# A change to a kernel

A Trainium2 kernel in Tile. Each change is traced through the code before it is run; then its result is given, and at the end why.

## The inputs

From the reference program:

~~~python
D_MODEL = 1024
BATCH = 1
SEQ = 1024
DEPTH = 1
DEC_BATCH = 8
DEC_SEQ = 4
PAST_LEN = 1024
PAGE_SIZE = 128
HEAD_DIM = 64
N_HEADS = D_MODEL // HEAD_DIM
CONV_HEADS = N_HEADS // 4
CONV_DIM = CONV_HEADS * HEAD_DIM
ATTN_HEADS = N_HEADS - CONV_HEADS
ATTN_DIM = ATTN_HEADS * HEAD_DIM
DIL_PAIRS = ((128, 1), (512, 4), (2048, 16))
N_DIL = len(DIL_PAIRS)
GROUP_HEADS = ATTN_HEADS // N_DIL
CONV_WIDTH = 3
N_BUCKETS = 32
MAX_DISTANCE = 2048
D_FF = ((8 * D_MODEL + 3 * 256 - 1) // (3 * 256)) * 256
PROJ_DIM = 3 * CONV_DIM + 3 * ATTN_DIM
EPS = 1e-6
NEG_INF = -1e30
ATTN_SCALE = HEAD_DIM ** -0.5
kernel_name = "hymba_conv_dilated_swa_adaln_step"
_first_inputs = setup_inputs
_narrow_inputs = setup_inputs
~~~

The reference program's inputs, by name, type and shape:

~~~text
x_prompt: float32 [1, 1024, 1024]
x_sample: float32 [8, 4, 1024]
state_conv: float32 [1, 8, 2, 256]
cache_kv1: float32 [1, 8, 128, 2, 4, 64]
cache_kv2: float32 [1, 8, 512, 2, 4, 64]
cache_kv3: float32 [1, 8, 1024, 2, 4, 64]
c_prompt: float32 [1, 1024]
c_sample: float32 [8, 1024]
w_ada: float32 [1, 1024, 6144]
b_ada: float32 [1, 6144]
norm1_g: float32 [1, 1024]
norm2_g: float32 [1, 1024]
w_in: float32 [1, 1024, 3072]
conv_w: float32 [1, 3, 256]
gn_conv: float32 [1, 256]
gn_attn: float32 [1, 768]
w_out: float32 [1, 1024, 1024]
w_gate: float32 [1, 1024, 2816]
w_up: float32 [1, 1024, 2816]
w_down: float32 [1, 2816, 1024]
rel_bias: float32 [32, 12]
final_g: float32 [1024]
~~~

## The kernel

This version passes the check below. Parts that the changes do not touch are left out, as marked.

~~~python
from contextlib import ExitStack, contextmanager, nullcontext
import numpy as np
import concourse.bass as bass
import concourse.tile as tile
from concourse import mybir
from concourse.masks import make_identity
from concourse._compat import with_exitstack
F32 = mybir.dt.float32
F32R = mybir.dt.float32r
AF = mybir.ActivationFunctionType
ALU = mybir.AluOpType
AX = mybir.AxisListType
DRAM = bass.MemoryType.DRAM
PSUM = bass.MemoryType.PSUM
P = 128
D = 1024
KT = 8
SEQ = 1024
NB = 8
NT = 4
NS = NB * NT
T = SEQ + NS
DFF = 2816
EPS = 1e-6
NEG = -1e30
BIG = 3e38
DIL = (1, 4, 16)
LBUF = (128, 512, 1024)
NSTRIP = 383
TBS = ((0, 384), (384, 384), (768, 288))
NSUB = T // 2
NQ = NSUB // 2
FH = DFF // P // 2
OBS = ((0, 272), (272, 256), (528, 272), (800, 256))
CHUNKS = ((0, 3), (3, 3), (6, 3), (9, 2))
def bcast(ap, dim, n):
    dims = [list(x) for x in ap.ap]
    dims.insert(dim, [0, n])
    return bass.AP(tensor=ap.tensor, offset=ap.offset, ap=dims)
def dram_ap(t, offset, dims):
    return bass.AP(tensor=t.tensor, offset=t.offset + offset, ap=[list(x) for x in dims])
def flip(x, d, m0, n):
    a = x[:, 0:1]
    return bass.AP(tensor=a.tensor, offset=a.offset + SEQ // d - 1 - m0,
                   ap=[list(a.ap[0]), [-1, n], [SEQ // d, d]])
# ... lines 46 to 55 left out
):
# ... lines 57 to 60 left out
    cp = ctx.enter_context(tc.tile_pool(name="cp", bufs=1))
    wp = ctx.enter_context(tc.tile_pool(name="wp", bufs=2))
    sm = ctx.enter_context(tc.tile_pool(name="sm", bufs=2))
    ua = ctx.enter_context(tc.tile_pool(name="ua", bufs=16, reuse_waits="tile"))
    dr = ctx.enter_context(tc.tile_pool(name="dr", bufs=1, space=DRAM))
    pp = ctx.enter_context(tc.tile_pool(name="pp", bufs=2, space=PSUM))
    cnt = [0]
    def nm(s):
        cnt[0] += 1
        return f"{s}_{cnt[0]}"
    def ps(tag):
        bufs = {"mm": 2, "s": 3, "pt": 2, "o": 1}[tag]
        return pp.tile([P, 512], F32, tag=tag, bufs=bufs, name=nm("ps" + tag))
    def act(out, in_, func=AF.Copy, **kw):
        return nc.scalar.activation(out, in_, func, **kw)
    nc.scalar.preload_act_table_set("natural_log_exp_and_others")
    ident = cp.tile([P, P], F32, name="ident")
    make_identity(nc, ident)
    ones = cp.tile([P, P], F32, name="ones")
    nc.vector.memset(ones, 1.0)
    epst = cp.tile([P, 1], F32, name="epst")
    nc.vector.memset(epst, EPS)
    xT_d = dr.tile([P, KT, T], F32, name="xT_d")
    a_d = dr.tile([P, 2, FH, T], F32, name="a_d")
    strip_d = dr.tile([12, NSTRIP], F32, name="strip_d")
    st_d = dr.tile([3, 64, P], F32, name="st_d")
    wgt_d = dr.tile([3, 32, P], F32, name="wgt_d")
    qs_d = dr.tile([3, NS, 256], F32, name="qs_d")
    def rstd_from(ss_ap, n, out_ap):
        act(out_ap, ss_ap, AF.Ln, bias=epst[:ss_ap.shape[0]], scale=1.0 / n)
        return act(out_ap, out_ap, AF.Exp, scale=-0.5)
    def in_order(after):
        return nullcontext() if after is None else tc.issue_after(after.ins)
    last_w = [None, None]
    pre_done = [None]
    def load_raw(src, nk):
        raw = wp.tile([P, T], F32, tag="raw", bufs=3, name=nm("raw"))[:, :D].rearrange("p (k c) -> p k c", c=P)
        with in_order(last_w[1]):
            last_w[0] = nc.sync.dma_start(raw[:, :nk], src)
        return raw
    def split_high(raw, nk):
        wh = wp.tile([P, KT, P], F32R, tag="wh", bufs=2, name=nm("wh"))
        wl = wp.tile([P, KT, P], F32R, tag="wl", bufs=2, name=nm("wl"))
        act(wh[:, :nk], raw[:, :nk])
        return wh, wl
    def split_raw(raw, nk):
        wh, wl = split_high(raw, nk)
        with in_order(pre_done[0]):
            nc.vector.tensor_sub(wl[:, :nk], raw[:, :nk], wh[:, :nk].bitcast(F32))
        return wh, wl
    def load_w(src, nk):
        with tc.high_priority():
            return split_raw(load_raw(src, nk), nk)
    @contextmanager
    def program_order():
        bb = nc.cur_bb.bb
        n0 = len(bb.instructions)
        yield
        prev = {}
        for i in list(bb.instructions)[n0:]:
            if i.engine in (nc.tensor.engine, nc.vector.engine, nc.scalar.engine, nc.gpsimd.engine):
                if i.engine in prev:
                    tc.add_manual_dep(i, prev[i.engine], mybir.DependencyInfo(
                        mybir.DependencyClass.NoSync, mybir.DependencyReason.DATA), reason="program order")
                prev[i.engine] = i.name
    def mm3(out, wh, wl, pairs, order=None):
        n = len(pairs)
        for i, (h, l) in enumerate(pairs):
            k = order[i] if order else i
            nc.tensor.matmul(out, wh[:, k], h, start=(i == 0), stop=False)
            nc.tensor.matmul(out, wh[:, k], l, start=False, stop=False)
            last = nc.tensor.matmul(out, wl[:, k], h, start=False, stop=(i == n - 1))
        return last
    def unit(pool, name, shape=(P, T), dt=F32):
        return pool.tile(list(shape), dt, tag="u", name=nm(name))
    sv = cp.tile([P, 78], F32, name="sv")
    SV_N1, SV_N2, SV_GC, SV_GA, SV_CW = 48, 56, 64, 66, 72
    modt = cp.tile([P, 6, KT, 9], F32, name="modt")
    amod = cp.tile([P, 2, KT, 9], F32, name="amod")
    cT = cp.tile([P, KT, 32], F32, name="cT")
    rel97 = cp.tile([97, 12], F32, name="rel97")
    hm = cp.tile([P, 4], F32, name="hm")
    w_ada_v = w_ada[0].rearrange("(k p) (w c) -> p k w c", p=P, w=6)
    def ada_finish(psa, dests, fill=None):
        sb = sm.tile([P, P], F32, tag="adasb", bufs=1, name=nm("adasb"))
# ... lines 146 to 148 left out
        pt = ps("pt")
        last = nc.tensor.transpose(pt[:, :P], sb, ident)
# ... lines 151 to 157 left out
    def ada_rest():
        todo = [(w, k) for w in range(2, 6) for k in range(KT)]
        raws = []
        def load():
            if len(raws) < len(todo):
                w, k = todo[len(raws)]
                raw = ring()
                nc.sync.dma_start(raw[:, :D], w_ada_v[:, k, w])
                raws.append(raw)
# ... lines 167 to 169 left out
        for s, (w, k) in enumerate(todo):
# ... lines 171 to 176 left out
            if k == KT - 1:
                sb = sm.tile([P, 384], F32, tag="tmp", bufs=4, name=nm("adasb"))
                nc.vector.tensor_copy(sb[:, :256], psa[:, :256])
                pt = ps("pt")
# ... lines 181 to 191 left out
    def spread(queue, ticks, steps):
        plan[queue] = [ticks, steps]
    def tick(queue):
        ticks, steps = plan[queue]
        n = -(-steps // ticks) if ticks > 0 else 0
        plan[queue] = [ticks - 1, steps - n]
        advance(queue, n)
    def advance(queue, n):
        while n > 0 and queues[queue]:
            try:
                next(queues[queue][0])
                n -= 1
            except StopIteration:
                queues[queue].pop(0)
    def scale_mod(i, k, n):
        g0 = (SV_N1, SV_N2)[i]
        for kk in range(k, k + n):
            nc.vector.tensor_scalar(amod[:, i, kk], modt[:, 1 + 3 * i, kk], 1.0, sv[:, g0 + kk:g0 + kk + 1],
                                    op0=ALU.add, op1=ALU.mult)
    def modulate(tb, x, o, rb):
        t0, n = OBS[tb]
        n_p = min(n, SEQ - t0)
        for k in range(0, KT, 4):
            c = x[:, k:k + 4, o:o + n]
            nc.vector.tensor_mul(c, c, bcast(rb[:, :n], 1, 4))
            for i in range(k, k + 4):
                c = x[:, i, o:o + n_p]
                act(c, c, AF.Identity, scale=amod[:, 1, i, 0:1], bias=modt[:, 3, i, 0:1])
        if n_p < n:
            tv = x[:, :, o + n_p:o + n]
            t4 = tv.rearrange("p k (b t) -> p k b t", t=NT)
            nc.gpsimd.tensor_mul(t4, t4, bcast(amod[:, 1, :, 1:9], 3, NT))
            nc.gpsimd.tensor_add(t4, t4, bcast(modt[:, 3, :, 1:9], 3, NT))
    w_in_v = w_in[0].rearrange("(k p) c -> p k c", p=P)
    h_hi = [unit(ua, "hh", dt=F32R) for _ in range(KT)]
    h_lo = [unit(ua, "hl", dt=F32R) for _ in range(KT)]
    xp = tc.alloc_tile_pool(name="xp", bufs=1, reuse_waits="tile")
    xT = xp.tile([P, KT, T], F32, name="xT")
    with tc.tile_pool(name="sp", bufs=1) as sp, program_order():
        wa = {}
        def load_ada(q):
            for kk in range(4):
                t = sp.tile([P, 2, 2, 256], F32, tag="xn", bufs=11, name=nm("wa"))
                for i in range(2):
                    last_w[1] = nc.sync.dma_start(t[:, i], w_ada_v[:, 2 * kk + i, 0:2, 256 * q:256 * q + 256])
                wa[q, kk] = t
        ss = sp.tile([P, 9], F32, name="ss")
        nc.vector.memset(ss, 1.0)
        rs = sp.tile([P, 9], F32, name="rs")
        nc.vector.memset(cT, 0.0)
        x_rows = []
        def load_x(t):
            n = rows_of(t)
            xn = sp.tile([P, D], F32, tag="xn", bufs=11, name=nm("xn"))
            nc.sync.dma_start(xn[:n], x_prompt[0, P * t:P * t + P] if t < 8 else
                              x_sample.rearrange("b t f -> (b t) f"))
            x_rows.append(xn)
        def rows_of(t):
            return P if t < 8 else NS
        def x_square(t):
            n = rows_of(t)
            xn = x_rows[t]
            junk = sp.tile([P, D], F32, tag="junk", bufs=3, name=nm("junk"))
            if t in (1, 3, 4):
                nc.vector.tensor_tensor_reduce(junk[:n], xn[:n], xn[:n], scale=1.0, scalar=0.0, op0=ALU.mult,
                                               op1=ALU.add, accum_out=ss[:n, t:t + 1])
            else:
                act(junk[:n], xn[:n], AF.Square, accum_out=ss[:n, t:t + 1])
# ... lines 260 to 263 left out
                pt = ps(("pt", "mm", "s")[(2 * t + kh) % 3] if t < 6 else ("mm", "s")[kh] if t == 6 else "pt")
# ... lines 265 to 273 left out
        def x_diag(tb):
            a = 3 * tb
            rstd_from(ss[:, a:a + 3], D, rs[:, a:a + 3])
            out = []
            for t in range(a, a + 3):
                n = rows_of(t)
                dg = sm.tile([P, 384], F32, tag="tmp", bufs=4, name=nm("dg"))[:, :P]
                nc.vector.tensor_scalar(dg[:n, :n], ident[:n, :n], rs[:n, t:t + 1], None, op0=ALU.mult)
                out.append(dg)
            return out
        def keep_warm(out, n):
            for _ in range(n):
                nc.tensor.matmul(out[:, :P], ones, ones, start=True, stop=True)
        def x_rstd(tb, dgs):
            pr = ps("o")
            keep_warm(pr, (6, 4, 2)[tb])
            for i, dg in enumerate(dgs):
                n = rows_of(3 * tb + i)
                nc.tensor.matmul(pr[:, P * i:P * i + n], ones[:n], dg[:n, :n], start=True, stop=True)
            rb = sm.tile([P, 384], F32, tag="acc", bufs=3, name=nm("rb"))
            nc.vector.tensor_copy(rb[:, :TBS[tb][1]], pr[:, :TBS[tb][1]])
            return rb
        c9 = sp.tile([9, D], F32, tag="junk", bufs=3, name="c9")
        nc.scalar.dma_start(c9[0:1], c_prompt)
        nc.scalar.dma_start(c9[1:9], c_sample)
        svr = sm.tile([P, 384], F32, tag="tmp", bufs=4, name="svr")[:78, :P]
# ... lines 300 to 303 left out
        def silu_c():
            pc = ps("pt")
            for k in range(KT):
                nc.tensor.transpose(pc[:, 9 * k:9 * k + 9], c9[:, P * k:P * k + P], ident[:9, :9])
            cs = sm.tile([P, 2, 72], F32, tag="adasb", bufs=1, name="cs")
            act(cs[:, 0], pc[:, :72], AF.Exp, scale=-1.0)
            nc.vector.tensor_scalar(cs[:, 0], cs[:, 0], 1.0, None, op0=ALU.add)
            nc.vector.reciprocal(cs[:, 1], cs[:, 0])
            nc.vector.tensor_mul(cT[:, :, 0:9], pc[:, :72].rearrange("p (k b) -> p k b", b=9),
                                 cs[:, 1].rearrange("p (k b) -> p k b", b=9))
        def vectors():
            psv = ps("pt")
            nc.tensor.transpose(psv[:, :78], svr, ident[:78, :78])
            nc.vector.tensor_copy(sv, psv[:, :78])
# ... lines 318 to 332 left out
        oh = sp.tile([P, D], F32, tag="xn", bufs=11, name="oh")
# ... lines 334 to 337 left out
        def bias_strips():
            pst = ps("pt")
            nc.tensor.matmul(pst[:12, :NSTRIP], rel97, oh[:97, :NSTRIP], start=True, stop=True)
            so = sm.tile([P, 384], F32, tag="tmp", bufs=4, name="so")
            nc.vector.tensor_copy(so[:12, :NSTRIP], pst[:12, :NSTRIP])
            nc.sync.dma_start(strip_d, so[:12, :NSTRIP])
        pw = ps("o")
        for _ in range(8):
            nc.tensor.matmul(pw[:, :P], ones, ones, start=True, stop=True)
        pre_ps = {}
        def ada_products(q):
            psa = ps("o")
            if q == 0:
                keep_warm(psa, 3)
            for k in range(KT):
                for j in range(4):
                    nc.tensor.matmul(psa[32 * j:32 * j + 32, :P], cT[:, k, :],
                                     wa[q, k // 2][:, k % 2, j // 2, P * (j % 2):P * (j % 2) + P],
                                     start=(k == 0), stop=(k == KT - 1), tile_position=(0, 32 * j))
            return psa
        xh = {}
        def x_norm(q, tbs=range(3)):
            for tb in tbs:
                t0, n = TBS[tb]
                t = sp.tile([P, D], F32, tag="junk", bufs=3, name=nm("xh"))
                for i in range(2):
                    xh[tb, 2 * q + i] = t[:, 384 * i:384 * i + n]
                    nc.gpsimd.tensor_mul(t[:, 384 * i:384 * i + n], xT[:, 2 * q + i, t0:t0 + n], rbs[tb][:, :n])
        def mod_finish(q, psa, fill=None):
            ada_finish(psa, [(0, 0, 2 * q, 2), (2, 1, 2 * q, 2)], fill)
            scale_mod(0, 2 * q, 2)
        def high(tb, k):
# ... lines 370 to 373 left out
            tmp = sm.tile([P, 384], F32, tag="tmp", bufs=4, name=nm("tmp"))
# ... lines 375 to 390 left out
            return tmp
        def low(tb, k, tmp):
            t0, n = TBS[tb]
            n_p = min(n, SEQ - t0)
            hi, lo = h_hi[k][:, t0:t0 + n], h_lo[k][:, t0:t0 + n]
            if k < 2:
                nc.vector.scalar_tensor_tensor(lo[:, :n_p], tmp[:, :n_p], modt[:, 0, k, 0:1],
                                               hi[:, :n_p].bitcast(F32), op0=ALU.add, op1=ALU.subtract)
            else:
                eng = nc.gpsimd if tb == 2 else nc.vector
                eng.tensor_sub(lo, tmp[:, :n], hi.bitcast(F32))
        def norm1_split(q, psa):
            mod_finish(q, psa)
            todo = []
            for tb in range(3):
                for k in range(2 * q, 2 * q + 2):
                    todo.append((tb, k, high(tb, k)))
                    if len(todo) > 2:
                        low(*todo.pop(0))
            for x in todo:
                low(*x)
            if q < 3:
                x_norm(q + 1)
# ... lines 414 to 446 left out
        t0 = [high(0, k) for k in range(2)]
# ... lines 448 to 464 left out
        xs_n = sm.tile([P, 384], F32, tag="tmp", bufs=4, name="xs_n")[:, :2 * NS].rearrange("p (k t) -> p k t", k=2)
# ... lines 466 to 495 left out
    ub = ctx.enter_context(tc.tile_pool(name="ub", bufs=10, side="right", reuse_waits="tile"))
    def ring():
        return unit(ub, "ring")
    def w_in_tile(m):
        return load_w(w_in_v[:, :, P * m:P * m + P], KT)
    def project(m, evac):
        last = None
        if m not in w_pre:
            wh, wl = w_in_tile(m)
        for tb, (t0, n) in enumerate(TBS):
# ... lines 506 to 518 left out
    stt = [cp.tile([P, 2, 32], F32, name=f"stt{g}") for g in range(3)]
    sstat = cp.tile([P, 3, 2], F32, name="sstat")
    osamp = [cp.tile([P, 64], F32, name=f"os{g}") for g in range(3)]
    def proj_res(m, d, scale, eng):
        x = ring()
        mlen = SEQ // d
# ... lines 525 to 542 left out
    def natural(x, blks, tag, bufs):
        o = ap_.tile([P, 8, P], F32, tag=tag, bufs=bufs, name=nm(tag))
        for i in range(0, len(blks), 4):
            sub = blks[i:i + 4]
            pt = ps("pt")
            for j, b in enumerate(sub):
                nc.tensor.transpose(pt[:, P * j:P * j + P], x[:, P * b:P * b + P], ident)
            act(o[:, i:i + len(sub)], pt[:, :P * len(sub)].rearrange("p (j f) -> p j f", f=P))
        return o
# ... lines 552 to 566 left out
    def prompt_pair(g, pair, q, k, vn, bias):
        for b in range(8):
# ... lines 569 to 581 left out
            pt_ = ap_.tile([P, 2, 256], F32, tag="p", bufs=2, name=nm("p"))
# ... lines 583 to 590 left out
            tps = ps("pt")
# ... lines 592 to 595 left out
            ptt = ap_.tile([P, 2, 2, P], F32, tag="ptt", bufs=2, name=nm("ptt"))
# ... lines 597 to 607 left out
    def load_bias(g, pair):
        bias = ap_.tile([P, 2, 256], F32, tag="bias", bufs=2, name=nm("bias"))
        h0 = (4 * g + 2 * pair) * NSTRIP
        if g < 2:
            nc.sync.dma_start(bias, dram_ap(strip_d, h0, [[1, P], [NSTRIP, 2], [1, 256]]))
        else:
            nc.vector.memset(bias[:, :, :P], NEG)
            for rr in range(2):
                nc.sync.dma_start(bias[64 * rr:64 * rr + 64, :, 64 * rr:64 * rr + 64],
                                  dram_ap(strip_d, h0 + 192, [[1, 64], [NSTRIP, 2], [1, 64]]))
        return bias
    def sample_new(g, qs, ks, vs):
        lb = LBUF[g]
        nat = {}
        for name, pair_t in (("q", qs), ("k", ks), ("v", vs)):
            pt = ps("pt")
            for j in range(2):
                nc.tensor.transpose(pt[:NS, P * j:P * j + P], pair_t[j][:, SEQ:T], ident)
            nt = ap2.tile([NS, 256], F32, tag="nat" + name, bufs=1, name=nm("nat" + name))
# ... lines 627 to 637 left out
        sn = ap2.tile([NS, NT, NB, 4], F32, tag="sn", bufs=1, name=nm("sn"))
# ... lines 639 to 643 left out
    def n_steps(g):
        return NB // 2 if g == 2 else NB
    def cache_rows(g, b, which, th):
# ... lines 647 to 649 left out
        t = ap2.tile([P, 2, 256], F32, tag="kc", bufs=4, name=nm("kc"))
# ... lines 651 to 659 left out
    def query_rows(g, b, th):
        qb = ap2.tile([P, 2, 256], F32, tag="qb", bufs=4, name=nm("qb"))
        parts = ((2 * b, 0, 64), (2 * b + 1, 64, 64)) if g == 2 else ((b, 0, P),)
        for i, p0, n in parts:
            t0 = NT * i + 2 * th
            nc.sync.dma_start(qb[p0:p0 + n], bcast(qs_d[g, t0:t0 + 2].rearrange("t c -> (t c)"), 0, n)
                              .rearrange("p (t c) -> p t c", t=2))
        return qb
    def sample_scores(g, vnew, sn):
        st = ap2.tile([P, NT, NB, 4], F32, tag="st", bufs=1, name=nm("st"))
        red = st
        if g == 2:
            red = ap2.tile([P, NT, NB // 2, 4], F32, tag="red", bufs=1, name=nm("red"))
# ... lines 673 to 675 left out
        def load():
            if len(rows) < len(steps):
                b, th = steps[len(rows)]
                kc = rows[-1][0] if g == 0 and th else cache_rows(g, b, 0, th)
                rows.append((kc, query_rows(g, b, th)))
# ... lines 681 to 692 left out
    def sample_soft(g, vnew, sn, st, red):
        ni = 64 if g == 2 else P
        psc = ps("s")
        if g == 2:
            half = ap2.tile([P, 64], F32, tag="half", bufs=1, name="half")
# ... lines 698 to 705 left out
        pr_ = ap2.tile([P, 160], F32, tag="prs", bufs=1, name=nm("prs"))
        nc.vector.tensor_tensor_reduce(pr_, psc[:, :160], bss[g], scale=-1.0, scalar=BIG, op0=ALU.add, op1=ALU.min,
                                       accum_out=sstat[:, g, 0:1])
        act(pr_, pr_, AF.Exp, scale=-1.0, bias=sstat[:, g, 0:1], accum_out=sstat[:, g, 1:2])
        if g == 2:
            nc.vector.tensor_copy(pr_[:, 64:P], pr_[:, :64])
        ptp = ps("pt")
# ... lines 713 to 716 left out
        for th in range(2):
            z = ap2.tile([P, 2, nb, 32], F32, tag="qb", bufs=4, name=nm("ptz"))
# ... lines 719 to 727 left out
        pnw = ap2.tile([NS, P], F32, tag="pnw", bufs=1, name=nm("pnw"))
        nc.vector.tensor_copy(pnw, ptp[:NS, P:2 * P])
        def v_rows(b):
            if b < nb:
                v0 = cache_rows(g, b, 1, 0)
                return v0, v0 if g == 0 else cache_rows(g, b, 1, 1)
# ... lines 734 to 739 left out
        for b in range(nb):
# ... lines 741 to 747 left out
            if b + 1 == nb:
                om = ap2.tile([P, 4, 64], F32, tag="kc", bufs=4, name=nm("om"))
# ... lines 750 to 752 left out
    def stats_out(g):
        pt = ps("pt")
        nc.tensor.transpose(pt[:64, :P], stt[g].rearrange("p s c -> p (s c)"), ident)
        sb = ap2.tile([64, P], F32, tag="natk", bufs=1, name=nm("stsb"))
# ... lines 757 to 767 left out
    def sample_bias():
        mask = ap2.tile([P, 2, NS], F32, tag="half", bufs=1, name="smask")
        nc.sync.dma_start(mask, c_blk.rearrange("k (g s) -> k g s", g=2))
        for g in range(3):
            h0 = 4 * g * NSTRIP
            new = ap2.tile([P, NT], F32, tag="sbn", bufs=3, name=nm("sbn"))
# ... lines 774 to 788 left out
    bss = [cp.tile([P, 160], F32, name=f"bs{g}") for g in range(3)]
    yt = []
    for g in range(3):
        d = DIL[g]
        bias = None
        qs, ks, vs = [], [], []
        kblk = ([7], [1, 3, 5, 7], list(range(8)))[g]
        for j in range(2):
# ... lines 797 to 806 left out
            if xp is not None:
# ... lines 808 to 812 left out
                ap_ = tc.alloc_tile_pool(name="ap", bufs=1, reuse_waits="tile")
                ap2 = tc.alloc_tile_pool(name="ap2", bufs=1, side="right", reuse_waits="tile")
# ... lines 815 to 829 left out
    mg = ap_.tile([32, 3, 2, P], F32, tag="vn", bufs=3, name="mg")
# ... lines 831 to 837 left out
    mt = ap_.tile([32, 8, P], F32, tag="vn", bufs=3, name="mt")
    def like(ap, g):
        return ap.rearrange("p (m r) -> p m r", r=DIL[g])
# ... lines 841 to 854 left out
    for g in range(3):
        d = DIL[g]
        for j in range(2):
            wb = ap_.tile([P, SEQ], F32, tag="vn", bufs=3, name=nm("wb"))
# ... lines 859 to 864 left out
    scr = sm.tile([P, 384], F32, tag="tmp", bufs=4, name="scr")[:16, :256]
    nc.sync.dma_start(scr, state_conv[0].rearrange("b t c -> (b t) c"))
    cst = ap2.tile([P, 2, 18], F32, name="cst")
    conv = []
    def conv_in(j):
        u = ring()
        z = ring()
        us = sm.tile([P, NB, 6], F32, tag="us", bufs=2, name=nm("us"))
        zs = sm.tile([P, NB, NT], F32, tag="zs", bufs=2, name=nm("zs"))
        pt = ps("pt")
        nc.tensor.transpose(pt[:, :16], scr[:, P * j:P * j + P], ident[:16, :16])
        nc.vector.tensor_copy(us[:, :, 0:2], pt[:, :16].rearrange("p (b t) -> p b t", t=2))
        def ev_c(tb, t0, n, o):
            act(u[:, t0:t0 + n], o[:, :n])
        def ev_x(tb, t0, n, o):
            nc.vector.tensor_mul(u[:, t0:t0 + n], u[:, t0:t0 + n], o[:, :n])
        project(2 + j, ev_c)
        last = project(4 + j, ev_x)
        with tc.high_priority():
            nc.vector.tensor_copy(us[:, :, 2:6], u[:, SEQ:T].rearrange("p (b t) -> p b t", t=NT))
            nc.vector.tensor_copy(cst[:, j, 0:2], u[:, SEQ - 2:SEQ])
            nc.vector.tensor_copy(cst[:, j, 2:18].rearrange("p (b t) -> p b t", t=2), us[:, :, 4:6])
            cw = [sv[:, SV_CW + 2 * w + j:SV_CW + 2 * w + j + 1] for w in range(3)]
            nc.vector.tensor_scalar(z[:, :SEQ], u[:, :SEQ], cw[2], None, op0=ALU.mult)
            for w, s in ((1, 1), (0, 2)):
                nc.vector.scalar_tensor_tensor(z[:, s:SEQ], u[:, :SEQ - s], cw[w], z[:, s:SEQ],
                                               op0=ALU.mult, op1=ALU.add)
            nc.vector.tensor_scalar(zs, us[:, :, 2:6], cw[2], None, op0=ALU.mult)
            for w in (1, 0):
                nc.vector.scalar_tensor_tensor(zs, us[:, :, w:w + NT], cw[w], zs, op0=ALU.mult, op1=ALU.add)
            nc.vector.tensor_copy(z[:, SEQ:T], zs.rearrange("p b t -> p (b t)"))
        conv.append(z)
        return last
    def conv_gate(j):
        z = conv[j]
        def ev_b(tb, t0, n, o):
            nc.vector.tensor_mul(z[:, t0:t0 + n], z[:, t0:t0 + n], o[:, :n])
        return project(j, ev_b)
# ... lines 903 to 905 left out
    pt = ps("pt")
    for j in range(2):
        nc.tensor.transpose(pt[:18, P * j:P * j + P], cst[:, j], ident)
    cso = ap2.tile([18, 256], F32, tag="natk", name="cso")
# ... lines 910 to 912 left out
    def segments(tb, d):
        t0, n = OBS[tb]
        if d is None:
            return [(slice(0, n), lambda x: x[:, :n], lambda x: x)]
        if d == 0:
            return [(slice(0, n), lambda x: x[:, t0:t0 + n], lambda x: x)]
        n_p = min(n, SEQ - t0)
        out = [(slice(0, n_p), lambda x: flip(x, d, t0 // d, n_p // d), lambda x: x.rearrange("p (m r) -> p m r", r=d))]
        if n_p < n:
            out.append((slice(n_p, n), lambda x: x[:, SEQ:T], lambda x: x))
        return out
    def squares(srcs, tb, eng):
        n = OBS[tb][1]
        acc = sm.tile([P, 384], F32, tag="acc", bufs=3, name=nm("acc"))
        for i, (s, d) in enumerate(srcs):
            t = acc if i == 0 else sm.tile([P, 384], F32, tag="tmp", bufs=4, name=nm("sq"))
            for sl, src, dst in segments(tb, d):
                act(dst(t[:, sl]), src(s), AF.Square)
            if i:
                eng.tensor_add(acc[:, :n], acc[:, :n], t[:, :n])
        return acc
    last_rstd = [None]
    def rstd_rows(acc, tb, n_feat, tag, after=None, bank="o"):
        n = OBS[tb][1]
        p = ps(bank)
        with in_order(after):
            nc.tensor.matmul(p[:, :n], ones, acc[:, :n], start=True, stop=True)
        out = sm.tile([P, 384], F32, tag=tag, bufs=1, name=nm(tag))
        last_rstd[0] = rstd_from(p[:, :n], n_feat, out[:, :n])
        return out
    feats = [(c, 0) for c in conv] + [(y, DIL[i // 2]) for i, y in enumerate(yt)]
    acc_y = squares(feats[2:], 0, nc.vector)
    rb_y = rstd_rows(acc_y, 0, 768, "rbb1", after_gate, "pt")
    conv_gate(1)
    m_hi = [[unit(ua, "mh", (P, 2, NSUB), F32R) for _ in range(4)] for _ in range(2)]
    m_lo = [[unit(ua, "ml", (P, 2, NSUB), F32R) for _ in range(4)] for _ in range(2)]
    def m_cols(x, tb, k):
        t0, n = OBS[tb]
        o = t0 - NSUB * (tb // 2)
        return x[tb // 2][k // 2][:, k % 2, o:o + n]
    def mixed(tb, ks, rbb):
        n = OBS[tb][1]
        for k in ks:
            gcol = SV_GC + k
            x, d = feats[k]
            hi = m_cols(m_hi, tb, k)
            t = sm.tile([P, 384], F32, tag="tmp", bufs=4, name=nm("mx"))
            for sl, src, dst in segments(tb, d):
                nc.vector.scalar_tensor_tensor(dst(t[:, sl]), src(x), sv[:, gcol:gcol + 1], dst(rbb[:, sl]),
                                               op0=ALU.mult, op1=ALU.mult)
            act(hi, t[:, :n])
            eng = nc.gpsimd if k % 4 else nc.vector
            eng.tensor_sub(m_cols(m_lo, tb, k), t[:, :n], hi.bitcast(F32))
# ... lines 966 to 968 left out
    def psb():
        rot[0] += 1
        return ps(("mm", "s")[rot[0] % 2])
    def add_gated(w, m, t0, n, x, o):
        n_p = min(n, SEQ - t0)
        nc.vector.scalar_tensor_tensor(x[:, :n_p], o[:, :n_p], modt[:, w, m, 0:1], x[:, :n_p],
                                       op0=ALU.mult, op1=ALU.add)
        if n_p < n:
            tmp = sm.tile([P, NB, NT], F32, tag="gs", bufs=2, name=nm("gs"))
            nc.vector.tensor_mul(tmp, o[:, n_p:n].rearrange("p (b t) -> p b t", t=NT),
                                 bcast(modt[:, w, m, 1:9], 2, NT))
            nc.vector.tensor_add(x[:, n_p:n], x[:, n_p:n], tmp.rearrange("p b t -> p (b t)"))
    def new_x2(pool, s):
        t = pool.tile([P, KT, NSUB], F32, name=f"x2_{s}")
        nc.sync.dma_start(t, xT_d[:, :, NSUB * s:NSUB * s + NSUB])
        return t
    def sample_merge():
        sg = cp.tile([P, 8], F32, name="sg")
        nc.vector.tensor_reduce(sg[:, 0:1], sstat[:, :, 0], op=ALU.min, axis=AX.X)
        act(sg[:, 1:4], sstat[:, :, 0], AF.Exp, scale=-1.0, bias=sg[:, 0:1])
        nc.vector.tensor_mul(sg[:, 4:7], sg[:, 1:4], sstat[:, :, 1])
        nc.vector.tensor_reduce(sg[:, 7:8], sg[:, 4:7], op=ALU.add, axis=AX.X)
        nc.vector.reciprocal(sg[:, 7:8], sg[:, 7:8])
        nc.vector.tensor_scalar(sg[:, 1:4], sg[:, 1:4], sg[:, 7:8], None, op0=ALU.mult)
        for g in range(3):
            od = ap2.tile([P, 2, 64], F32, tag="od", bufs=1, name=nm("od"))
            for i in range(2):
                nc.vector.tensor_scalar(od[:, i], osamp[g], sg[:, 1 + g:2 + g], None, op0=ALU.mult)
            pso = ps("pt")
            nc.tensor.transpose(pso[:, :P], od.rearrange("p i e -> p (i e)"), ident)
            for j in range(2):
                for h in range(2):
                    pr = slice(64 * h, 64 * h + 64)
                    nc.vector.tensor_copy(
                        yt[2 * g + j][pr, SEQ:T].rearrange("p (b t) -> p b t", t=NT),
                        pso[pr, :P].rearrange("p (t b h) -> p b t h", t=NT, b=NB)[:, :, :, 2 * j + h])
    mixed(0, range(2, KT), rb_y)
    mixed(0, range(2), rstd_rows(squares(feats[:2], 0, nc.vector), 0, 256, "rbb0", None, "pt"))
    ap_.release()
    xa = tc.alloc_tile_pool(name="xa", bufs=1, reuse_waits="tile")
    x2 = [new_x2(xa, 0), None]
    def out_product(w, m, tb):
        t0, n = OBS[tb]
        o = psb()
        last = mm3(o[:, :n], *w, [(m_cols(m_hi, tb, k), m_cols(m_lo, tb, k)) for k in order], order)
        with tc.high_priority():
            add_gated(2, m, t0, n, x2[tb // 2][:, m, t0 % NSUB:t0 % NSUB + n], o)
        return last
    def w_out_tile(m):
        return load_w(w_out_v[:, :, P * m:P * m + P], KT)
    def norm2_squares(tb, eng):
        t0, n = OBS[tb]
        o = t0 % NSUB
        acc = squares([(x2[tb // 2][:, k, o:o + n], None) for k in range(KT)], tb, eng)
        nc.scalar.dma_start(xT_d[:, :, t0:t0 + n], x2[tb // 2][:, :, o:o + n])
        return acc
    def norm2(tb, acc, after):
        modulate(tb, x2[tb // 2], OBS[tb][0] % NSUB, rstd_rows(acc, tb, D, "rbb1", after))
    def mixed_rest(tb, acc, after):
        mixed(tb, range(2, KT), rstd_rows(acc[0], tb, 768, "rbb1", after))
        mixed(tb, range(2), rstd_rows(acc[1], tb, 256, "rbb0", after))
    def mixed_squares(tb):
        return squares(feats[2:], tb, nc.gpsimd), squares(feats[:2], tb, nc.gpsimd)
    xs = [[], []]
    w1 = None
    def combos(s, pools, tp, bufs, eng):
        h = x2[s]
        b = [[h[:, 4 * i:4 * i + 4, NQ * j:NQ * j + NQ] for j in range(2)] for i in range(2)]
        t1, t2 = [tp.tile([P, T], F32, tag="raw", bufs=bufs, name=nm("tt")).rearrange("p (k t) -> p k t", k=4)
                  for _ in range(2)]
        def split(src):
            pool = pools.pop(0)
            hi, lo = [pool.tile([P, 4, NQ], F32R, tag="u", bufs=2, name=nm(x)) if pool is w1 else
                      unit(pool, x, (P, 4, NQ), F32R) for x in ("xh", "xl")]
            act(hi, src)
            nc.vector.tensor_sub(lo, src, hi.bitcast(F32))
            xs[s].append((hi, lo))
        split(b[0][0])
        split(b[1][0])
        eng.tensor_sub(t1, b[0][1], b[0][0])
        eng.tensor_sub(t2, b[1][1], t1)
        split(t2)
        eng.tensor_sub(t2, b[1][0], t2)
        split(t1)
        eng.tensor_sub(t1, b[1][1], b[0][1])
        split(t1)
        split(b[1][1])
        split(t2)
    acc_m = mixed_squares(1)
    w_o = [w_out_tile(m) for m in range(2)]
    last = out_product(w_o[0], 0, 0)
    mixed_rest(1, acc_m, last)
    out_product(w_o[1], 1, 0)
    acc_m = mixed_squares(2)
    out_product(w_o[0], 0, 1)
    last = out_product(w_o[1], 1, 1)
    mixed_rest(2, acc_m, last)
    for m in range(2, KT):
        w_o = w_out_tile(m)
        out_product(w_o, m, 0)
        last = out_product(w_o, m, 1)
        if m == 3:
            sample_merge()
            acc_m = mixed_squares(3)
        if m == 5:
            mixed_rest(3, acc_m, last)
    acc_2 = [norm2_squares(0, nc.gpsimd), norm2_squares(1, nc.vector)]
    ap2.release()
    sw = tc.alloc_tile_pool(name="sw", bufs=1, side="right", reuse_waits="tile")
    xb = tc.alloc_tile_pool(name="xb", bufs=1, side="right", reuse_waits="tile")
    x2[1] = new_x2(xb, 1)
    for m in range(KT):
        w_o = w_out_tile(m)
        out_product(w_o, m, 2)
        last = out_product(w_o, m, 3)
        if m < 2:
            norm2(m, acc_2[m], last)
    xt = tc.alloc_tile_pool(name="xt", bufs=1, reuse_waits="tile")
    combos(0, [ua] * 4 + [ub] * 3, xt, 2, nc.gpsimd)
    acc_2 = [norm2_squares(2, nc.gpsimd), norm2_squares(3, nc.vector)]
    xt.release()
    xa.release()
    w3 = tc.alloc_tile_pool(name="w3", bufs=1, reuse_waits="tile")
    w1 = tc.alloc_tile_pool(name="w1", bufs=1, reuse_waits="tile")
# ... lines 1093 to 1098 left out
    for g in range(3):
        lb = LBUF[g]
        for b in range(NB):
            src = caches[g][0, b].rearrange("l w h e -> (l w h e)")[NT * 512:]
            dst = o_kvs[g][0, b].rearrange("l w h e -> (l w h e)")[:(lb - NT) * 512]
            copies.append((dst.rearrange("(a c) -> a c", a=16), src.rearrange("(a c) -> a c", a=16)))
    def weight_units(w, f):
        with tc.high_priority():
            r1 = load_raw(w[:, :, P * f:P * f + P], KT)
            r2 = w3.tile([P, T], F32, tag="raw", bufs=3, name=nm("raw"))[:, :D].rearrange("p (k c) -> p k c", c=P)
            last_w[0] = nc.sync.dma_start(r2, w[:, :, P * (f + FH):P * (f + FH) + P])
            s1 = sw.tile([P, 4, P], F32, tag="sw", bufs=2, name=nm("sw"))
        def pair(p, q):
            wh = wp.tile([P, KT, P], F32R, tag="wh", bufs=2, name=nm("wh"))
            wl = wp.tile([P, KT, P], F32R, tag="wl", bufs=2, name=nm("wl"))
            for i, x in enumerate((p, q)):
                if x is not None:
                    h = wh[:, 4 * i:4 * i + 4]
                    act(h, x)
                    nc.vector.tensor_sub(wl[:, 4 * i:4 * i + 4], x, h.bitcast(F32))
            return [(wh, wl, 0), (wh, wl, 4)]
# ... lines 1120 to 1138 left out
    def block_product(w, f, lanes, sgs, up, hook=None):
        units = weight_units(w, f)
        banks = [[ps("s") for _ in lanes], [ps("pt") for _ in lanes], [ps("mm") for _ in lanes]]
        keep = {}
        def put(i, row, quarter, bank, other):
            o = banks[bank][i][:, :NQ]
            c = sgs[i][:, row, NQ * quarter:NQ * quarter + NQ]
            if up:
                if other is not None:
                    nc.vector.tensor_add(other, o, other)
                nc.vector.tensor_mul(c, c, o if other is None else other)
            else:
                if other is not None:
                    nc.vector.tensor_add(c, o, other)
                if hook:
                    held.append((c, o if other is None else c))
                else:
                    silu[0] = act(c, o if other is None else c, AF.Silu)
        def hold(i, name, bank):
            if name == "p1":
                t = w1.tile([P, NQ], F32, tag="p1", bufs=2, name=nm("p1"))
            else:
                t = sm.tile([P, 384], F32, tag="tmp", bufs=4, name=nm(name))[:, :NQ]
            act(t, banks[bank][i][:, :NQ])
            keep[i, name] = t
        started = set()
        for step, bank in enumerate((0, 1, 0, 2, 0, 2, 0)):
            wh, wl, k0 = next(units)
            for i, s in enumerate(lanes):
# ... lines 1168 to 1176 left out
                with tc.high_priority():
                    if step == 0:
                        hold(i, "p1", 0)
                    elif step == 1:
                        put(i, 0, 0, 1, keep[i, "p1"])
                    elif step == 2:
                        hold(i, "u2", 0)
                    elif step == 3:
                        hold(i, "p5", 2)
                    elif step == 4:
                        put(i, 1, 1, 0, keep[i, "p5"])
                    elif step == 5:
                        put(i, 0, 1, 2, keep[i, "u2"])
                    else:
                        put(i, 1, 0, 0, None)
            if hook and step == 5:
                hook(last)
        with tc.high_priority():
            for c, o in held:
# ... lines 1196 to 1198 left out
        for _ in range(2):
# ... lines 1200 to 1203 left out
    def ffn_pair(f, lanes, pool, bufs, hook=None):
        sgs = [pool.tile([P, 2, NSUB], F32, tag="sg", bufs=bufs, name=nm("sg")) for _ in lanes]
        block_product(w_g_v, f, lanes, sgs, False, hook)
        block_product(w_u_v, f, lanes, sgs, True)
        for s, sg in zip(lanes, sgs):
            nc.scalar.dma_start(a_d[:, :, f, NSUB * s:NSUB * s + NSUB], sg)
    def norm2_rest(last):
        norm2(2, acc_2[0], last)
        norm2(3, acc_2[1], last)
    ffn_pair(0, [0], w1, 1, norm2_rest)
    combos(1, [ua] * 4 + [ub] * 2 + [w1], w3, 3, nc.vector)
    xb.release()
    w2 = tc.alloc_tile_pool(name="w2", bufs=1, side="right", reuse_waits="tile")
    for f in range(1, FH):
        ffn_pair(f, [0, 1], w2, 4)
        if f == 4:
            ffn_pair(0, [1], w2, 4)
    w1.release()
    w3.release()
    w2.release()
    sw.release()
    d1 = ctx.enter_context(tc.tile_pool(name="d1", bufs=1, reuse_waits="tile"))
    d2 = ctx.enter_context(tc.tile_pool(name="d2", bufs=1, side="right", reuse_waits="tile"))
    x2m = []
    def final_rows(t, fg):
# ... lines 1229 to 1232 left out
        st2 = sm.tile([P, 4], F32, tag="st2", bufs=2, name=nm("st2"))
        yo = d2.tile([P, D], F32, tag="yo", bufs=2, name=nm("yo"))
        for i in range(2):
            act(yo[:n, 512 * i:512 * i + 512], pa[i][:n], AF.Square, accum_out=st2[:n, i:i + 1])
        nc.vector.tensor_add(st2[:n, 2:3], st2[:n, 0:1], st2[:n, 1:2])
        rstd_from(st2[:n, 2:3], D, st2[:n, 3:4])
        for i in range(2):
            nc.vector.scalar_tensor_tensor(yo[:n, 512 * i:512 * i + 512], pa[i][:n], st2[:n, 3:4],
                                           fg[:n, 512 * i:512 * i + 512], op0=ALU.mult, op1=ALU.mult)
        nc.sync.dma_start(y_prompt[0, P * t:P * t + P] if t < 8 else y_sample.rearrange("b t f -> (b t) f"), yo[:n])
    a_pools = [ua] * 12 + [ua] * 4 + [ub] * 8 + [ub] * 2 + [ua] * 10 + [ua] * 2 + [ub] * 6
    def load_a(f0, nf):
        out = []
        for f in range(f0, f0 + nf):
            for i in range(2):
                raw = wp.tile([P, T], F32, tag="raw", bufs=3, name=nm("a"))
                nc.sync.dma_start(raw, a_d[:, i, f])
                ah = unit(a_pools.pop(0), "ah", dt=F32R)
                al = unit(a_pools.pop(0), "al", dt=F32R)
                with tc.high_priority():
                    act(ah, raw)
                    nc.vector.tensor_sub(al, raw, ah.bitcast(F32))
                out.append((i, f - f0, ah, al))
        return out
    def load_down(f0, nf, m):
        with tc.high_priority():
            raw = wp.tile([P, T], F32, tag="raw", bufs=3, name=nm("raw"))
            r = raw[:, :D].rearrange("p (k c) -> p k c", c=P)
            for i in range(2):
                nc.sync.dma_start(r[:, nf * i:nf * i + nf], w_d_v[:, i, f0:f0 + nf, P * m:P * m + P])
            return split_raw(r, 2 * nf)
    def down(w, a, nf, m, t0, n):
        o = psb()
        for j, (i, f, ah, al) in enumerate(a):
            wh, wl = w[0][:, nf * i + f], w[1][:, nf * i + f]
            nc.tensor.matmul(o[:, :n], wh, ah[:, t0:t0 + n], start=(j == 0), stop=False)
            nc.tensor.matmul(o[:, :n], wh, al[:, t0:t0 + n], start=False, stop=False)
            nc.tensor.matmul(o[:, :n], wl, ah[:, t0:t0 + n], start=False, stop=(j == 2 * nf - 1))
        add_gated(5, m, t0, n, x2m[m][:, t0:t0 + n], o)
    a = load_a(*CHUNKS[0])
    for m in range(KT):
        x = (d1 if m < 7 else d2).tile([P, T], F32, tag="x2", bufs=7 if m < 7 else 1, name=nm("x2"))
        nc.sync.dma_start(x, xT_d[:, m])
        x2m.append(x)
    for c, (f0, nf) in enumerate(CHUNKS):
        if f0 + nf < FH:
            for m in range(KT):
                w = load_down(f0, nf, m)
                for t0, n in TBS:
                    down(w, a, nf, m, t0, n)
            a = load_a(*CHUNKS[c + 1])
            continue
        with in_order(silu[0]):
            nc.scalar.preload_act_table_set("natural_log_exp_and_others")
        fg = d2.tile([P, D], F32, name="fg")
        nc.scalar.dma_start(fg, bcast(final_g, 0, P))
        for tb, (t0, n) in enumerate(TBS):
            for m in range(KT):
                down(load_down(f0, nf, m), a, nf, m, t0, n)
            for t in range(3 * tb, 3 * tb + 3):
                final_rows(t, fg)
def _buckets(dist):
    dist = np.asarray(dist, np.int32)
    large = 16 + (np.log(np.maximum(dist, 1).astype(np.float32) / 16)
                  / np.log(2048 / 16) * 16).astype(np.int32)
    large = np.minimum(large, 31)
    return np.where(dist < 16, dist, large).astype(np.int32)
# ... lines 1300 to 1316 left out
_INS = ["x_prompt", "x_sample", "state_conv", "cache_kv1", "cache_kv2", "cache_kv3", "c_prompt", "c_sample",
        "w_ada", "b_ada", "norm1_g", "norm2_g", "w_in", "conv_w", "gn_conv", "gn_attn", "w_out",
        "w_gate", "w_up", "w_down", "rel_bias", "final_g"]
_CONSTS = ["c_onehot", "c_ohs", "c_sel", "c_blk", "c_hm"]
_OUTS = [(1, 1024, 1024), (8, 4, 1024), (1, 1, 2, 256), (1, 1, 128, 2, 4, 64), (1, 1, 512, 2, 4, 64),
         (1, 1, 1024, 2, 4, 64), (1, 8, 2, 256), (1, 8, 128, 2, 4, 64), (1, 8, 512, 2, 4, 64),
         (1, 8, 1024, 2, 4, 64)]
def kernel(**inputs):
# ... lines 1325 to 1330 left out
    for name in _INS + _CONSTS:
        a = np.ascontiguousarray(data[name])
        arrays[f"in_{name}_dram"] = a
        args.append(nc.dram_tensor(f"in_{name}_dram", a.shape, mybir.dt.from_np(a.dtype), kind="ExternalInput").ap())
    for i, shape in enumerate(_OUTS):
        args.append(nc.dram_tensor(f"out_{i}_dram", shape, F32, kind="ExternalOutput").ap())
# ... lines 1337 to 1341 left out
~~~

## The check

Each version is built for the chip and then run in the instruction-level simulator with its race detector on. The run must end, and the outputs must be finite and agree with the reference within bounds. A version can fail by a data race, a semaphore race, a deadlock, NaN or inf, wrong values, a read of memory that it has not written, or a refusal by the build. The simulator fills memory that was never written with NaN and refuses most reads of bytes that still belong to an earlier tile. Tile gives a tile its slot at its first write; tiles of one tag take their slots in the order in which the code first writes them, while other ready work may be reordered; a deadlock over slots is found when the kernel is built.

## Change 1, to the kernel above

~~~diff
--- before.py
+++ after.py
@@ -81,7 +81,7 @@
     epst = cp.tile([P, 1], F32, name="epst")
     nc.vector.memset(epst, EPS)
     xT_d = dr.tile([P, KT, T], F32, name="xT_d")
-    a_d = dr.tile([P, 2, FH, T], F32, name="a_d")
+    a_d = [dr.tile([P, 2, n, T], F32, name=f"a_d{i}") for i, (_, n) in enumerate(CHUNKS)]
     strip_d = dr.tile([12, NSTRIP], F32, name="strip_d")
     st_d = dr.tile([3, 64, P], F32, name="st_d")
     wgt_d = dr.tile([3, 32, P], F32, name="wgt_d")
@@ -216,7 +216,10 @@
             nc.vector.tensor_mul(c, c, bcast(rb[:, :n], 1, 4))
             for i in range(k, k + 4):
                 c = x[:, i, o:o + n_p]
-                act(c, c, AF.Identity, scale=amod[:, 1, i, 0:1], bias=modt[:, 3, i, 0:1])
+                if i % 4 == 3 and tb > 1:
+                    nc.vector.tensor_scalar(c, c, amod[:, 1, i, 0:1], modt[:, 3, i, 0:1], op0=ALU.mult, op1=ALU.add)
+                else:
+                    act(c, c, AF.Identity, scale=amod[:, 1, i, 0:1], bias=modt[:, 3, i, 0:1])
         if n_p < n:
             tv = x[:, :, o + n_p:o + n]
             t4 = tv.rearrange("p k (b t) -> p k b t", t=NT)
@@ -943,6 +946,7 @@
     feats = [(c, 0) for c in conv] + [(y, DIL[i // 2]) for i, y in enumerate(yt)]
     acc_y = squares(feats[2:], 0, nc.vector)
     rb_y = rstd_rows(acc_y, 0, 768, "rbb1", after_gate, "pt")
+    acc_m = squares(feats[2:], 1, nc.gpsimd)
     conv_gate(1)
     m_hi = [[unit(ua, "mh", (P, 2, NSUB), F32R) for _ in range(4)] for _ in range(2)]
     m_lo = [[unit(ua, "ml", (P, 2, NSUB), F32R) for _ in range(4)] for _ in range(2)]
@@ -1016,14 +1020,23 @@
         return last
     def w_out_tile(m):
         return load_w(w_out_v[:, :, P * m:P * m + P], KT)
-    def norm2_squares(tb, eng):
+    acc_x = {}
+    def norm2_square(tb, m, eng):
         t0, n = OBS[tb]
         o = t0 % NSUB
-        acc = squares([(x2[tb // 2][:, k, o:o + n], None) for k in range(KT)], tb, eng)
-        nc.scalar.dma_start(xT_d[:, :, t0:t0 + n], x2[tb // 2][:, :, o:o + n])
-        return acc
-    def norm2(tb, acc, after):
-        modulate(tb, x2[tb // 2], OBS[tb][0] % NSUB, rstd_rows(acc, tb, D, "rbb1", after))
+        if m == 0:
+            acc_x[tb] = sm.tile([P, 272], F32, tag="acx", bufs=2, name=nm("acx"))
+        a = acc_x[tb][:, :n]
+        t = a if m == 0 else sm.tile([P, 384], F32, tag="tmp", bufs=4, name=nm("sq"))[:, :n]
+        act(t, x2[tb // 2][:, m, o:o + n], AF.Square)
+        if m:
+            eng.tensor_add(a, a, t)
+        if m == KT - 1:
+            nc.scalar.dma_start(xT_d[:, :, t0:t0 + n], x2[tb // 2][:, :, o:o + n])
+    def norm2_rstd(tb, after, tag, bank):
+        return rstd_rows(acc_x[tb], tb, D, tag, after, bank)
+    def norm2(tb, rb):
+        modulate(tb, x2[tb // 2], OBS[tb][0] % NSUB, rb)
     def mixed_rest(tb, acc, after):
         mixed(tb, range(2, KT), rstd_rows(acc[0], tb, 768, "rbb1", after))
         mixed(tb, range(2), rstd_rows(acc[1], tb, 256, "rbb0", after))
@@ -1031,7 +1044,7 @@
         return squares(feats[2:], tb, nc.gpsimd), squares(feats[:2], tb, nc.gpsimd)
     xs = [[], []]
     w1 = None
-    def combos(s, pools, tp, bufs, eng):
+    def combos(s, pools, tp, bufs, eng, second=None):
         h = x2[s]
         b = [[h[:, 4 * i:4 * i + 4, NQ * j:NQ * j + NQ] for j in range(2)] for i in range(2)]
         t1, t2 = [tp.tile([P, T], F32, tag="raw", bufs=bufs, name=nm("tt")).rearrange("p (k t) -> p k t", k=4)
@@ -1045,6 +1058,8 @@
             xs[s].append((hi, lo))
         split(b[0][0])
         split(b[1][0])
+        if second is not None:
+            second()
         eng.tensor_sub(t1, b[0][1], b[0][0])
         eng.tensor_sub(t2, b[1][1], t1)
         split(t2)
@@ -1054,38 +1069,45 @@
         split(t1)
         split(b[1][1])
         split(t2)
-    acc_m = mixed_squares(1)
     w_o = [w_out_tile(m) for m in range(2)]
     last = out_product(w_o[0], 0, 0)
-    mixed_rest(1, acc_m, last)
+    norm2_square(0, 0, nc.vector)
+    mixed_rest(1, (acc_m, squares(feats[:2], 1, nc.vector)), last)
     out_product(w_o[1], 1, 0)
+    norm2_square(0, 1, nc.vector)
     acc_m = mixed_squares(2)
     out_product(w_o[0], 0, 1)
+    norm2_square(1, 0, nc.vector)
     last = out_product(w_o[1], 1, 1)
+    norm2_square(1, 1, nc.vector)
     mixed_rest(2, acc_m, last)
     for m in range(2, KT):
         w_o = w_out_tile(m)
         out_product(w_o, m, 0)
+        norm2_square(0, m, nc.gpsimd)
         last = out_product(w_o, m, 1)
+        norm2_square(1, m, nc.gpsimd if m < 6 else nc.vector)
         if m == 3:
             sample_merge()
             acc_m = mixed_squares(3)
         if m == 5:
             mixed_rest(3, acc_m, last)
-    acc_2 = [norm2_squares(0, nc.gpsimd), norm2_squares(1, nc.vector)]
     ap2.release()
     sw = tc.alloc_tile_pool(name="sw", bufs=1, side="right", reuse_waits="tile")
     xb = tc.alloc_tile_pool(name="xb", bufs=1, side="right", reuse_waits="tile")
     x2[1] = new_x2(xb, 1)
     for m in range(KT):
         w_o = w_out_tile(m)
-        out_product(w_o, m, 2)
-        last = out_product(w_o, m, 3)
-        if m < 2:
-            norm2(m, acc_2[m], last)
+        last = out_product(w_o, m, 2)
+        if m == 0:
+            rb = norm2_rstd(0, last, "rbb1", "o"), norm2_rstd(1, last, "rbb0", "pt")
+            norm2(0, rb[0])
+            norm2(1, rb[1])
+        norm2_square(2, m, nc.vector)
+        out_product(w_o, m, 3)
+        norm2_square(3, m, nc.vector)
     xt = tc.alloc_tile_pool(name="xt", bufs=1, reuse_waits="tile")
     combos(0, [ua] * 4 + [ub] * 3, xt, 2, nc.gpsimd)
-    acc_2 = [norm2_squares(2, nc.gpsimd), norm2_squares(3, nc.vector)]
     xt.release()
     xa.release()
     w3 = tc.alloc_tile_pool(name="w3", bufs=1, reuse_waits="tile")
@@ -1189,7 +1211,7 @@
                         put(i, 0, 1, 2, keep[i, "u2"])
                     else:
                         put(i, 1, 0, 0, None)
-            if hook and step == 5:
+            if hook and step == 2:
                 hook(last)
         with tc.high_priority():
             for c, o in held:
@@ -1206,12 +1228,15 @@
         block_product(w_g_v, f, lanes, sgs, False, hook)
         block_product(w_u_v, f, lanes, sgs, True)
         for s, sg in zip(lanes, sgs):
-            nc.scalar.dma_start(a_d[:, :, f, NSUB * s:NSUB * s + NSUB], sg)
+            c = min(f // 3, len(CHUNKS) - 1)
+            nc.scalar.dma_start(a_d[c][:, :, f - CHUNKS[c][0], NSUB * s:NSUB * s + NSUB], sg)
+    rb_s1 = []
     def norm2_rest(last):
-        norm2(2, acc_2[0], last)
-        norm2(3, acc_2[1], last)
+        rb_s1.append(norm2_rstd(2, last, "rbb1", "o"))
+        rb_s1.append(norm2_rstd(3, last, "rbb0", "pt"))
+        norm2(2, rb_s1[0])
     ffn_pair(0, [0], w1, 1, norm2_rest)
-    combos(1, [ua] * 4 + [ub] * 2 + [w1], w3, 3, nc.vector)
+    combos(1, [ua] * 4 + [ub] * 2 + [w1], w3, 3, nc.vector, lambda: norm2(3, rb_s1[1]))
     xb.release()
     w2 = tc.alloc_tile_pool(name="w2", bufs=1, side="right", reuse_waits="tile")
     for f in range(1, FH):
@@ -1241,18 +1266,18 @@
                                            fg[:n, 512 * i:512 * i + 512], op0=ALU.mult, op1=ALU.mult)
         nc.sync.dma_start(y_prompt[0, P * t:P * t + P] if t < 8 else y_sample.rearrange("b t f -> (b t) f"), yo[:n])
     a_pools = [ua] * 12 + [ua] * 4 + [ub] * 8 + [ub] * 2 + [ua] * 10 + [ua] * 2 + [ub] * 6
-    def load_a(f0, nf):
+    def load_a(c):
         out = []
-        for f in range(f0, f0 + nf):
+        for f in range(CHUNKS[c][1]):
             for i in range(2):
                 raw = wp.tile([P, T], F32, tag="raw", bufs=3, name=nm("a"))
-                nc.sync.dma_start(raw, a_d[:, i, f])
+                nc.sync.dma_start(raw, a_d[c][:, i, f])
                 ah = unit(a_pools.pop(0), "ah", dt=F32R)
                 al = unit(a_pools.pop(0), "al", dt=F32R)
                 with tc.high_priority():
                     act(ah, raw)
                     nc.vector.tensor_sub(al, raw, ah.bitcast(F32))
-                out.append((i, f - f0, ah, al))
+                out.append((i, f, ah, al))
         return out
     def load_down(f0, nf, m):
         with tc.high_priority():
@@ -1269,10 +1294,10 @@
             nc.tensor.matmul(o[:, :n], wh, al[:, t0:t0 + n], start=False, stop=False)
             nc.tensor.matmul(o[:, :n], wl, ah[:, t0:t0 + n], start=False, stop=(j == 2 * nf - 1))
         add_gated(5, m, t0, n, x2m[m][:, t0:t0 + n], o)
-    a = load_a(*CHUNKS[0])
+    a = load_a(0)
     for m in range(KT):
         x = (d1 if m < 7 else d2).tile([P, T], F32, tag="x2", bufs=7 if m < 7 else 1, name=nm("x2"))
-        nc.sync.dma_start(x, xT_d[:, m])
+        nc.gpsimd.dma_start(x, xT_d[:, m])
         x2m.append(x)
     for c, (f0, nf) in enumerate(CHUNKS):
         if f0 + nf < FH:
@@ -1280,7 +1305,7 @@
                 w = load_down(f0, nf, m)
                 for t0, n in TBS:
                     down(w, a, nf, m, t0, n)
-            a = load_a(*CHUNKS[c + 1])
+            a = load_a(c + 1)
             continue
         with in_order(silu[0]):
             nc.scalar.preload_act_table_set("natural_log_exp_and_others")
~~~

### Trace

1. Hunks in order.
- `a_d` becomes four DRAM tiles `a_d0..3`, of 3, 3, 3 and 2 rows.
- `modulate` moves every fourth k of blocks 2 and 3 to VectorE.
- `squares(feats[2:], 1, nc.gpsimd)` moves before `conv_gate(1)` (tags `acc`, `tmp`).
- `norm2_squares` becomes per-m `norm2_square`, with new tag `acx`, `[P, 272]`, two buffers in `sm`. `norm2_rstd` picks tag and bank.
- `combos` gains the callback `second`.
- The w_out loops interleave the squares. The rstd pair uses `rbb1`/bank `o` and `rbb0`/bank `pt`.
- The hook moves from step 5 to step 2, and `norm2(3)` moves into `combos(1)`.
- `load_a(c)` indexes the new tiles. The `x2m` loads move to the GpSimd queue.

2. `a_d` indices. The writer uses `c = min(f // 3, 3)` and row `f - CHUNKS[c][0]`. f=0 gives (0,0), f=5 gives (1,2), f=9 gives (3,0), f=10 gives `min(3,3)` and row 1. The reader covers `range(CHUNKS[c][1])`, so chunk 3 reads rows 0 and 1. Lane 1 of f=0 is written at f==4, before `load_a(0)`. Each row is written over 0..527 and 528..1055. The `name=f"a_d{i}"` form gives four distinct tiles, as `stt` gets three live ones.

3. Is the VectorE `modulate` operand legal? `tensor_scalar(c, c, amod[...0:1], modt[...0:1], mult, add)` has fp32 SBUF input and two `[P,1]` fp32 scalars. The Trainium skill requires two pointer scalars to share a dtype, and they do. The value is x*scale + bias, as in the ACTIVATE it replaces.

4. Rotation of `acc` (3 slots). Order: acc_y slot 0, early acc_m slot 1, `squares(feats[:2],0)` slot 2, `squares(feats[:2],1)` slot 0. acc_y was consumed by `rb_y`'s matmul earlier in the code. `mixed_squares(2)` takes slots 1 and 2; the readers of both, `mixed_rest(1)` and `mixed(0)`, come earlier. No cycle appears. The early squares read attention columns 272..527, while `conv_gate` touches only `z` in `conv`; the two do not overlap.

5. Does each square read x2 after its final add? `norm2_square(0,0)` follows `out_product(w_o[0],0,0)`, (0,1) follows `(w_o[1],1,0)`, (1,0) and (1,1) follow theirs. In the loop, m=2..7 each come after their product. At m=7 the store to `xT_d` precedes `norm2`, so unmodulated x2 is saved. Blocks 2 and 3 use offsets 0 and 272 in `x2[1]`, correctly.

6. Rotation of `acx` (2 slots). Blocks 0 and 1 hold both. At second-loop m=0 both `norm2_rstd` calls precede `norm2_square(2,0)`, so the slot's reader is traced first. `rstd_rows` reads `acc[:, :n]` with n at most 272, in bounds.

7. `rbb0`/`rbb1`. Their earlier users, `mixed_rest(3)` at m=5, are traced before. The rbb0 tile of block 3 lives from the hook into `combos(1)`, with no other `rbb0` request between.

8. Hook at step 2. With one lane, `s`, `pt` and `mm` each hold one block bank; `pt` has two, so the rstd matmul gets the other. The `pt` and `mm` requests of the up product come afterwards. Parts of `block_product` are left out and are not guessed at.

9. `combos(1)` order. The first two splits read columns 0..263; block 2's norm covers 0..271. `second()` then norms 272..527, before `b[0][1]` (264..527) is read. Complete.

10. `x2m` on GpSimd: fp32 to fp32, DRAM to SBUF, no transpose; legal on SWDGE. It needs the descriptor scratch in SBUF, which the skill puts at 16 KiB per partition, leaving 224 − 16 = 208 KiB = 212992 bytes.

11. Does `acx` fit? It adds 2·1088 = 2176 bytes to a pool live throughout. Bytes per partition:
- cp: 512+512+32+320+1728+576+1024+64+32+768+32+768+1920+32 = 8320.
- wp: 3·4224 + 2·4096 + 2·4096 = 29056.
- sm before: tmp 6144, acc 4608, adasb 576, us 384, zs 256, rbb 3072, gs 256, st2 64 = 15360; after, 17536.
- ua: 16·4224 = 67584.
- Base after, without ub: 122496.

12. First phase, `xp` with `sp`. `xT` is 8·1056·4 = 33792. `sp` has `xn` 11·4096 = 45056, `junk` 3·4096 = 12288, `ss` and `rs` 128: 57472. Sum: 122496+33792+57472 = 213760. Before the change it was 211584, within 212992 by 1408. The growth of 2176 takes it 768 over, and hidden `sp` tiles could only add. Dropping padding saves under 200 bytes, not enough.

13. Second phase, `w1` with `xb`. ub 42240, w3 12672, w1 8448+2112+4224 = 14784, xb 16896, sw 4096. Sum: 122496+42240+12672+14784+16896+4096 = 213184, 192 over; before it was 211008. `xt` phase: 122496+42240+16896+16896+4096+8448 = 211072, which fits. Final phase: d1 29568, d2 16512, total 210816, fits.

14. Could another limit apply? The construction of `nc` lies in the left-out part of `kernel`. A smaller scratch there would leave room; no printed line shows one. The new GpSimd DMAs need some scratch in any case.

15. Weighing. Dependencies, indices, slot order and operands all close. The finding left is the space total: two phases pass 208 KiB because of `acx`. The build would meet this before any simulation. The forecast is a refusal for lack of SBUF space, with doubt over the exact limit in the unseen constructor.

Verdict before the run: the build refuses it (chance of passing: 42 in 100).

### Result

The version was refused by the build.

~~~text
ValueError: Not enough space for pool "sp" with 56.125 kb per partition, max_allocated=0 in MemoryType.SB. There was 55.21875 kb per partition left
  Pool allocated at kernel.py:233
  line 1363, in kernel: hybrid_step(tc, *args)
~~~

## Trying a fix

Steps 11 and 12 found this: "sp" asks 56.125 kb (57472 bytes) and finds 55.21875 kb (56544), 928 short, with 2176 taken by `acx` in `sm`. The repair must also spare step 13's phase, so the sums move into one unit of `ub`, allocated after "sp" closes.

~~~diff
--- before.py
+++ after.py
@@ -1021,11 +1021,9 @@
     def w_out_tile(m):
         return load_w(w_out_v[:, :, P * m:P * m + P], KT)
-    acc_x = {}
+    acc_x = unit(ub, "acx")
     def norm2_square(tb, m, eng):
         t0, n = OBS[tb]
         o = t0 % NSUB
-        if m == 0:
-            acc_x[tb] = sm.tile([P, 272], F32, tag="acx", bufs=2, name=nm("acx"))
-        a = acc_x[tb][:, :n]
+        a = acc_x[:, t0:t0 + n]
         t = a if m == 0 else sm.tile([P, 384], F32, tag="tmp", bufs=4, name=nm("sq"))[:, :n]
         act(t, x2[tb // 2][:, m, o:o + n], AF.Square)
@@ -1035,5 +1033,6 @@
             nc.scalar.dma_start(xT_d[:, :, t0:t0 + n], x2[tb // 2][:, :, o:o + n])
     def norm2_rstd(tb, after, tag, bank):
-        return rstd_rows(acc_x[tb], tb, D, tag, after, bank)
+        t0, n = OBS[tb]
+        return rstd_rows(acc_x[:, t0:t0 + n], tb, D, tag, after, bank)
     def norm2(tb, rb):
         modulate(tb, x2[tb // 2], OBS[tb][0] % NSUB, rb)
~~~

Without `acx`, "sp" has 58720 bytes for 57472, and later pools return to their earlier totals. The four blocks fill disjoint columns of one T-wide unit. The new risk is slots: eight `feats` likely leave two of ten units; `combos(0)` takes six and `combos(1)` four, the last after the hook has read the sums. A wrong count would deadlock; faults hidden behind the refusal remain possible. Chance of passing: 80 in 100.

The patched version passed the check.

The run confirms the cure: "sp" fits, the later phases fit, and no deadlock over `ub` slots appears. The forecast's count of two free units rested partly on left-out lines; the pass shows there was room, not that count. The patched version, not run on a chip, keeps every part of the change and adds no order beyond the waits for a `ub` slot. It gives up one of ten `ub` units until the hook has read the sums.

## Why change 1 failed

The rule comes from the message and from how pools allocate: the slots of all pools open together must fit one partition's budget, and a pool's slots are reserved for its whole life. `sm` is open from start to end, so a tag first used after the first w_out product displaces `sp` at the very start. Before the change 1248 bytes were spare there, which protected these lines.

On a chip. The build refuses this version, so no program exists and nothing reaches a chip.

The trace in hindsight. Steps 11 and 12 decided it, with the real cause.

Step 12, "768 over": the message gives a shortfall of 928, so the earlier margin was 1248 and not 1408. The 160 bytes between are in left-out lines or in the limit; which one is not shown. Its `sp` total is exact, so no hidden tile adds to it.

Step 4, "read attention columns 272..527": those are token positions. `flip` reads physical columns 751 down to 496 for d=1. The closure holds, as `conv_gate` touches only `conv`.

Step 15, "two phases pass": step 13 missed the phase with `w2`. Its `sg` slots take 4·4224 = 16896, the same as `xb`, so by step 13's count it also totals 213184. The patched version is 2176 lower in all three and fits.

Step 8 rested partly on left-out `block_product` lines; the patched version passed with the hook at step 2. The doubt in step 14 about a smaller scratch is settled by the refusal.

To carry over. When a change adds a tag, or more or larger slots, to a pool, add the extra bytes to every phase in which that pool is open, including phases long before the first use of the new slots.
